# A change to a kernel

A Trainium2 kernel in raw Bass. Each change is traced through the code before it is run; then its result is given, and at the end why.

## The inputs

From the reference program:

~~~python
D_MODEL = 1024
BATCH = 1
SEQ = 1024
DEPTH = 1
GRID_W = 64
CTX_LEN = 256
N_MIXERS = 4
EPS = 1e-6
N_MOD = 6
FNET_GROUPS = 4
FNET_GROUP_DIM = D_MODEL // FNET_GROUPS
NA_HEADS = 16
NA_HEAD_DIM = D_MODEL // NA_HEADS
NA_WIN_ROWS = 8
NA_WIN_COLS = 16
SG_CHUNK = 128
SG_GROUPS = 4
SG_DIM = D_MODEL
SG_GROUP_DIM = SG_DIM // SG_GROUPS
ATT_HEADS = 16
ATT_KV_HEADS = 4
ATT_GROUP = ATT_HEADS // ATT_KV_HEADS
ATT_HEAD_DIM = D_MODEL // ATT_HEADS
ATT_Q_BLOCK = 128
ROPE_THETA = 10000.0
FFN_DIM = 2816
FFN_CONV = 3
DEPTH_2 = 2
ROPE_BASE = 10000.0
NORM_EPS = 1e-6
MLA_HEADS = D_MODEL // 128
MLA_QK_NOPE = 128
MLA_QK_ROPE = 64
MLA_V_DIM = 128
MLA_Q_LORA = 3 * D_MODEL // 8
MLA_KV_LORA = D_MODEL // 8
ATTN_Q_BLOCK = 128
POOL_WINDOWS = (2, 4, 8, 16)
POOL_GROUPS = len(POOL_WINDOWS)
POOL_GROUP_DIM = D_MODEL // POOL_GROUPS
MIX_A = MLA_HEADS * MLA_V_DIM
MIX_B = POOL_GROUPS * POOL_GROUP_DIM
EVEN_MIX = MIX_A + MIX_B
EVEN_IN = EVEN_SPLITS[-1] + EVEN_MIX
RET_DK = 256
def setup_inputs(seed=0):
    out = dict(first_inputs(seed))
    for name, value in second_inputs(seed + 1).items():
        if name != "x":
            out[name + "_2"] = value
    return out
def setup_inputs(seed=0):
    import zlib
    import numpy as np
    out = dict(_drawn_inputs(seed))
    spreads = {}
    factors = {'b_mod': 3.636,
     'g_norm_mix': 8.0,
     'g_norm_ffn': 6.438,
     'b_ffn_conv': 8.0,
     'a_q_norm_g_2': 8.0,
     'a_kv_norm_g_2': 8.0,
     'a_pool_scale_2': 4.788,
     'r_norm_g_2': 2.993,
     'r_gn_g_2': 6.817}
    for name, (base, spread) in spreads.items():
        noise = np.random.default_rng([zlib.crc32(name.encode()), seed]).standard_normal(out[name].shape)
        drawn = base * np.exp(spread * noise) if base else spread * noise
        out[name] = jnp.asarray(drawn.astype(out[name].dtype))
    for name, factor in factors.items():
        out[name] = (out[name] * factor).astype(out[name].dtype)
    return out
~~~

## The kernel

This version passes the check below. Parts that the changes do not touch are left out, as marked.

~~~python
from contextlib import ExitStack
import numpy as np
import concourse.bass as bass
from concourse import mybir
F32 = mybir.dt.float32
F32R = mybir.dt.float32r
I32 = mybir.dt.int32
ALU = mybir.AluOpType
ACT = mybir.ActivationFunctionType
AX_X = mybir.AxisListType.X
P = 128
D = 1024
L = 1024
KT = D // P
HALF = 512
EPS = 1e-6
FNET_G, FNET_C = 4, 256
FFN = 2816
FFN_T = FFN // P
Q_LORA, KV_LORA = 384, 128
HEADS, NOPE, ROPE, VDIM = 8, 128, 64, 128
ATT_SCALE = float((NOPE + ROPE) ** -0.5)
POOL_G, POOL_C = 4, 256
MIX = 2048
R_HEADS, R_DK, R_DV = 4, 256, 512
IB = 256
MASK_W = 2 * L - P
N_DFT, N_CDFT, N_FNET = 16, 1, KT
N_FFN = FFN_T // 2 * 6
N_A1 = 5 + KT + POOL_G
N_A2 = HEADS
N_MIX = MIX // P * 2
N_R2 = R_HEADS * 8
COUNTS = [N_DFT, N_CDFT, N_FNET, N_FFN, N_A1, N_A2, N_MIX, N_R2, N_MIX]
B_DFT, B_CDFT, B_FNET, B_FFN, B_A1, B_A2, B_A3, B_R2, B_R3, N_PANELS = [sum(COUNTS[:i]) for i in range(10)]
_COLS = [("c", KT), ("b_mod", 48), ("g_mix", KT), ("g_ffn", KT), ("conv", 3 * FFN_T), ("b_conv", FFN_T),
# ... lines 37 to 39 left out
COL = {}
N_COL = 0
# ... lines 42 to 44 left out
TWO_PI = 2.0 * np.pi
# ... lines 46 to 48 left out
ROUND = 1.5 * 2.0 ** 23
PI_IN = float(np.nextafter(np.float32(np.pi), np.float32(0)))
NORM_T = [KT, KT, KT, 3, 1, KT, KT]
NORM_N = [D, D, D, Q_LORA, KV_LORA, D, D]
SPLIT_T = [KT, KT, 3, 1, KT, KT]
def pool_window(g):
    return 2 << g
def pool_levels(g):
    out, lo, hi = [], 0, L
    for lv in range(g, -1, -1):
        a, b = (1, 0) if lv == 0 else (1 << (lv - 1), 1 << (lv - 1))
        out.append((a, b, lo, hi))
        lo, hi = lo - a, hi + b
    return out[::-1]
def edge_cols(g):
    at = COL["edge"] + sum(pool_window(q) - 1 for q in range(g))
    w = pool_window(g)
    return at, w // 2, w // 2 - 1
def pool_out(q):
    return (q // 2 + 1) % 2
def build(nc, xt_d, x_d, pan_d, wm_d, par_d, pos_d, ident_d, diff_d, out_d):
    ctx = ExitStack()
    with ctx:
        def place(name, shape, dt, at):
            with ExitStack() as s:
                if at:
                    s.enter_context(nc.sbuf_tensor(f"under_{name}", [P, at // 4], F32))
                return s.enter_context(nc.sbuf_tensor(name, shape, dt))
        def sem(name):
            return ctx.enter_context(nc.semaphore(name))
        K = 1024
        stage = place("stage", [P, 2, D], F32, 0)
        wh = place("wh", [P, 2, D], F32R, 8 * K)
        wl = place("wl", [P, 2, D], F32R, 16 * K)
        x = place("x", [P, KT, L], F32, 24 * K)
        hh = place("hh", [P, KT, L], F32R, 56 * K)
        hl = place("hl", [P, KT, L], F32R, 88 * K)
        par = place("par", [P, N_COL], F32, 120 * K)
        modc = place("modc", [P, 48], F32, 120 * K + 1200)
        s1 = place("s1", [P, KT], F32, 120 * K + 1392)
        s2 = place("s2", [P, KT], F32, 120 * K + 1424)
        sh2x = place("sh2x", [P, KT], F32, 120 * K + 1456)
        silu_c = place("silu_c", [P, KT], F32, 120 * K + 1488)
        rr = place("rr", [P, 8, KT], F32, 120 * K + 1520)
        stat = place("stat", [P, 64], F32, 120 * K + 1776)
        lgam = place("lgam", [P, 40], F32, 120 * K + 2032)
        ident = place("ident", [P, P], F32, 120 * K + 2192)
        ones = place("ones", [P, P], F32, 120 * K + 2704)
        rb = place("rb", [P, L], F32, 124 * K)
        trig_a = place("trig_a", [P, L], F32, 128 * K)
        sqb = place("sqb", [P, 2, L], F32, 132 * K)
        nacc = place("nacc", [P, L], F32, 140 * K)
        diag = place("diag", [P, KT, P], F32, 144 * K)
        tt = place("tt", [P, 2, L], F32, 148 * K)
        WMC = 384
        wm = place("wm", [P, 2, KT * WMC], F32, 124 * K)
        macc = place("macc", [P, 6 * D], F32, 148 * K)
        pq = place("pq", [P, 16, HALF], F32, 172 * K)
        pqh = place("pqh", [P, 2, 2, D], F32R, 124 * K)
        pql = place("pql", [P, 2, 2, D], F32R, 140 * K)
        zt = place("zt", [P, 2, L], F32, 156 * K)
        vs = place("vs", [P, HALF], F32, 164 * K)
        posi = place("posi", [P, L], I32, 172 * K)
        posf = place("posf", [P, L], F32, 176 * K)
        ang = place("ang", [P, L], F32, 180 * K)
        turns = place("turns", [P, L], F32, 203 * K + 512)
        hidh = place("hidh", [P, 2, 2, L], F32R, 164 * K)
        hidl = place("hidl", [P, 2, 2, L], F32R, 180 * K)
        gbuf = place("gbuf", [P, L + 2], F32, 132 * K)
        conv = place("conv", [P, L], F32, 137 * K)
        act_g = place("act_g", [P, L], F32, 141 * K)
        hid = place("hid", [P, L], F32, 145 * K)
        cqh = place("cqh", [P, 3, L], F32R, 24 * K)
        cql = place("cql", [P, 3, L], F32R, 36 * K)
        ckh = place("ckh", [P, 1, L], F32R, 48 * K)
        ckl = place("ckl", [P, 1, L], F32R, 52 * K)
        krh = place("krh", [P, L], F32R, 156 * K)
        krl = place("krl", [P, L], F32R, 160 * K)
        cqf = place("cqf", [P, 4, L], F32, 164 * K)
        dh = place("dh", [P, 2, L], F32R, 164 * K)
        dl = place("dl", [P, 2, L], F32R, 172 * K)
        PADW = L + 16
        ub = [place(f"ub{i}", [P, PADW], F32, 180 * K + i * 4160) for i in range(4)]
        kt_t = place("kt_t", [P, L], F32, 180 * K + 4 * 4160)
        ks_t = place("ks_t", [P, L], F32, 180 * K + 4 * 4160 + 4096)
        yp = place("yp", [P, 2, L], F32, 180 * K + 4 * 4160)
        qnh = place("qnh", [P, 2, L], F32R, 56 * K)
        qnl = place("qnl", [P, 2, L], F32R, 64 * K)
        qrh = place("qrh", [P, 2, L], F32R, 72 * K)
        qrl = place("qrl", [P, 2, L], F32R, 80 * K)
        knh = place("knh", [P, 2, L], F32R, 88 * K)
        knl = place("knl", [P, 2, L], F32R, 96 * K)
        vvh = place("vvh", [P, 2, L], F32R, 104 * K)
        vvl = place("vvl", [P, 2, L], F32R, 112 * K)
        prob = place("prob", [P, 4, L], F32, 132 * K)
        osb = place("osb", [P, 2, 256], F32, 148 * K)
        rt = place("rt", [P, 2, HALF], F32, 150 * K)
        pth = place("pth", [P, 2, KT, 256], F32R, 164 * K)
        ptl = place("ptl", [P, 2, KT, 256], F32R, 180 * K)
        rs_t = place("rs_t", [P, 2, HALF], F32, 196 * K)
        rf_t = place("rf_t", [P, 2, HALF], F32, 200 * K)
        ybuf = place("ybuf", [P, 2, 2, L], F32, 132 * K)
        sg = place("sg", [P, L], F32, 196 * K)
        yg = place("yg", [P, L], F32, 200 * K)
        vrh = place("vrh", [P, KT, R_DV], F32R, 24 * K)
        vrl = place("vrl", [P, KT, R_DV], F32R, 40 * K)
        rqh = place("rqh", [P, 2, L], F32R, 132 * K)
        rql = place("rql", [P, 2, L], F32R, 140 * K)
        rkh = place("rkh", [P, 2, L], F32R, 148 * K)
        rkl = place("rkl", [P, 2, L], F32R, 156 * K)
        rph = place("rph", [P, KT, IB], F32R, 164 * K)
        rpl = place("rpl", [P, KT, IB], F32R, 172 * K)
        cos_r = place("cos_r", [P, L], F32, 187 * K + 512)
        sin_r = place("sin_r", [P, L], F32, 191 * K + 512)
        mask = place("mask", [P, MASK_W], F32, 180 * K)
        rta = place("rta", [P, 4, HALF], F32, 195 * K + 512)
        mtmp = place("mtmp", [P, MASK_W], F32, 195 * K + 512)
        rsm = place("rsm", [P, 2, IB], F32, 124 * K)
        roa = place("roa", [P, IB], F32, 126 * K)
        rinv = place("rinv", [P, IB], F32, 127 * K)
        rsq = place("rsq", [P, 2, IB], F32, 128 * K)
        rstd = place("rstd", [P, IB], F32, 130 * K)
        ro = place("ro", [P, 4, IB], F32, 203 * K + 512)
        ps = ctx.enter_context(nc.psum_tensor("ps", [P, 8, HALF], F32))
        xs_d = nc.dram_tensor("x_spill", (P, KT, L), F32).ap()
        y_d = nc.dram_tensor("y_spill", (16, P, L), F32).ap()
        panel_in = [sem("panel_in0"), sem("panel_in1")]
        w_hi, w_ready, w_used = sem("w_hi"), sem("w_ready"), sem("w_used")
        wm_in = [sem("wm_in0"), sem("wm_in1")]
        xt_in = [sem(f"xt_in{i}") for i in range(4)]
        par_in, ident_in, x_in, pos_in = sem("par_in"), sem("ident_in"), sem("x_in"), sem("pos_in")
        ones_set, zero_set, c_ready = sem("ones_set"), sem("zero_set"), sem("c_ready")
        row_ss, row_std, row_inv, xh_done, xl_done = [sem(n) for n in ("row_ss", "row_std", "row_inv", "xh_done", "xl_done")]
        mod_step, pq_ev, mod_mm, mod_ready, mod_s = [sem(n) for n in ("mod_step", "pq_ev", "mod_mm", "mod_ready", "mod_s")]
        pq_scaled, pq_hi, pq_lo, c_mm, v_copied, z_ev, z_hi, z_lo = [
            sem(n) for n in ("pq_scaled", "pq_hi", "pq_lo", "c_mm", "v_copied", "z_ev", "z_hi", "z_lo")]
        pos_float, trig_step, trig_sin = sem("pos_float"), sem("trig_step"), sem("trig_sin")
        fnet_ev = sem("fnet_ev")
        nm_sq, nm_acc, nm_ss, nm_std, nm_r, nm_dg, nm_rb, nm_rbs = [
            sem(n) for n in ("nm_sq", "nm_acc", "nm_ss", "nm_std", "nm_r", "nm_dg", "nm_rb", "nm_rbs")]
        sp_t, sp_hi, sp_lo = sem("sp_t"), sem("sp_hi"), sem("sp_lo")
        g_ev, cv_step, silu_done, hid_done, hid_hi, hid_lo, dn_mm, dn_ev = [
            sem(n) for n in ("g_ev", "cv_step", "silu_done", "hid_done", "hid_hi", "hid_lo", "dn_mm", "dn_ev")]
        x3_done, spilled = sem("x3_done"), sem("spilled")
        a_ev, pw_mm, kr_dve, kr_act, pool_step, pool_d, pool_hi, pool_lo = [
            sem(n) for n in ("a_ev", "pw_mm", "kr_dve", "kr_act", "pool_step", "pool_d", "pool_hi", "pool_lo")]
        yp_out = [sem("yp_out0"), sem("yp_out1")]
        aux_mm, aux_ev, ax_hi, rope_shift, rope_sum, rope_hi, rope_lo = [
            sem(n) for n in ("aux_mm", "aux_ev", "ax_hi", "rope_shift", "rope_sum", "rope_hi", "rope_lo")]
        sc_mm, row_max, row_bias, exp_done, sum_inv, prob_ok, tp_mm, tp_hi, tp_lo = [
            sem(n) for n in ("sc_mm", "row_max", "row_bias", "exp_done", "sum_inv", "prob_ok", "tp_mm", "tp_hi", "tp_lo")]
        o_out = [sem("o_out0"), sem("o_out1")]
        y_in = [sem("y_in0"), sem("y_in1")]
        diff_in, gam_step, gam_exp, mask_step, mask_exp = [
            sem(n) for n in ("diff_in", "gam_step", "gam_exp", "mask_step", "mask_exp")]
        r_ev, r_sum, r_hi, r_lo, v_sum, v_mean, v_hi, v_lo = [
            sem(n) for n in ("r_ev", "r_sum", "r_hi", "r_lo", "v_sum", "v_mean", "v_hi", "v_lo")]
        s_mm, s_ev, p_hi, p_lo, o_mm, o_ev, o_sq, o_acc, var_mm, var_std, var_inv, o_normed, r_out = [
            sem(n) for n in ("s_mm", "s_ev", "p_hi", "p_lo", "o_mm", "o_ev", "o_sq", "o_acc", "var_mm", "var_std",
                             "var_inv", "o_normed", "r_out")]
        done = sem("done")
        block = ctx.enter_context(nc.Block())
        def col(name, i=0, n=1):
            return par[:, COL[name] + i:COL[name] + i + n]
        def slot_of(panel):
            return panel % 2
        @block.sync
        def _(sp):
            for n in range(N_DFT):
                if n >= 2:
                    sp.wait_ge(w_ready, n - 1)
                sp.dma_start(stage[:, n % 2], pan_d[n]).then_inc(panel_in[n % 2], 16)
                if n >= 2:
                    sp.wait_ge(mod_step, KT * (n - 1))
                sp.dma_start(wm[:, n % 2], wm_d[n]).then_inc(wm_in[n % 2], 16)
            with sp.Fori(N_DFT // 2, N_PANELS // 2) as i:
                for j in range(2):
                    sp.wait_ge(w_ready, 2 * i + j - 1)
                    sp.dma_start(stage[:, j], pan_d[bass.ds(2 * i + j, 1)].rearrange("a p n -> p (a n)")
                                 ).then_inc(panel_in[j], 16)
            sp.wait_ge(done, 16 * KT)
        @block.gpsimd
        def _(pool):
            def split(n, j, landed):
                pool.wait_ge(panel_in[j], landed)
                nc.gpsimd.tensor_copy(wh[:, j], stage[:, j]).then_inc(w_hi, 1)
                pool.wait_ge(w_hi, n + 1)
                nc.gpsimd.tensor_tensor(wl[:, j], stage[:, j], wh[:, j].bitcast(F32),
                                        ALU.subtract).then_inc(w_ready, 1)
            for j in range(2):
                split(j, j, 16)
            with pool.Fori(1, N_PANELS // 2) as i:
                for j in range(2):
                    pool.wait_ge(w_used, 2 * i + j - 1)
                    split(2 * i + j, j, 16 * i + 16)
        nb = [sum(NORM_T[:m]) for m in range(len(NORM_T))]
        sb = [sum(SPLIT_T[:q]) for q in range(len(SPLIT_T))]
        x_tiles = [x[:, k] for k in range(KT)]
        u_panel = [B_A1 + 5 + q + (q >= 4) + (q >= 6) for q in range(KT)]
        u_unit = [5 + q + 2 * (q >= 4) + 2 * (q >= 6) for q in range(KT)]
        pw_panel = [B_A1 + n for n in (9, 12, 15, 16)]
        pw_unit = [9, 13, 17, 19]
        def pv_unit(h, j, last):
            return 8 + 12 * h + j + (8 if j >= 2 and not last else 0)
        def pv_count(h, j, last):
            return 7 + 11 * h + j + 1 + (7 if j >= 2 and not last else 0)
        def proj_unit(h):
            return 0 if isinstance(h, int) and h == 0 else 12 * h - 2
        N_MC = MIX // P // 2
        @block.tensor
        def _(pe):
            def mm3(out, a_hi, a_lo, b_hi, b_lo, first, last):
                nc.tensor.matmul(out, a_hi, b_lo, start=first, stop=False)
                nc.tensor.matmul(out, a_lo, b_hi, start=False, stop=False)
                return nc.tensor.matmul(out, a_hi, b_hi, start=False, stop=last)
            def linear(slot, bank, rhs_hi, rhs_lo, tiles=KT, blk=0, width=P):
                for h in range(2):
                    for k in range(tiles):
                        c = (blk + k) * P
                        last = mm3(ps[:width, bank + h], wh[:, slot, c:c + width], wl[:, slot, c:c + width],
                                   rhs_hi(k)[:, h * HALF:(h + 1) * HALF], rhs_lo(k)[:, h * HALF:(h + 1) * HALF],
                                   k == 0, k == tiles - 1)
                return last
            def norm_sums(m):
                pe.wait_ge(nm_acc, nb[m] + NORM_T[m])
                for t in range(KT):
                    last = nc.tensor.matmul(ps[:, 7, t:t + 1], nacc[:, t * P:(t + 1) * P], ones[:, 0:1],
                                            start=True, stop=True)
                last.then_inc(nm_ss, 1)
            def norm_spread(s):
                pe.wait_ge(nm_dg, KT * (s + 1))
                if s:
                    pe.wait_ge(nm_rbs, s)
                for t in range(KT):
                    last = nc.tensor.matmul(ps[:, 5 + t // 4, (t % 4) * P:(t % 4 + 1) * P], ones[:], diag[:, t],
                                            start=True, stop=True)
                last.then_inc(nm_rb, 1)
            def wait_split(q):
                pe.wait_ge(sp_lo, sb[q] + SPLIT_T[q])
            h_hi, h_lo = (lambda k: hh[:, k]), (lambda k: hl[:, k])
            for f0 in (0, 4):
                for t in range(KT):
                    n = f0 * 2 + t
                    pe.wait_ge(w_ready, n + 1)
                    if f0 == 0:
                        pe.wait_ge(xl_done, t + 1)
                    for f in range(4):
                        for c in range(2):
# ... lines 297 to 300 left out
                            last = mm3(ps[:, 2 * f + c], hh[:, t, a], hl[:, t, a], wh[:, n % 2, b], wl[:, n % 2, b],
                                       t == 0, t == KT - 1)
                    last.then_inc(w_used, 1)
            pe.wait_ge(mod_step, N_DFT * KT)
            pe.wait_ge(ones_set, 1)
# ... lines 306 to 310 left out
            sc = slot_of(B_CDFT)
            pe.wait_ge(w_ready, B_CDFT + 1)
            for n in range(KT):
                g, m = n // 2, n % 2
# ... lines 315 to 325 left out
                for k in range(2):
                    blk = slice((m * 2 + k) * P, (m * 2 + k + 1) * P)
                    last = mm3(ps[:, 6 + n % 2, 0:2], wh[:, sc, blk], wl[:, sc, blk],
                               pqh[:, g % 2, k, HALF:HALF + 2], pql[:, g % 2, k, HALF:HALF + 2], k == 0, k == 1)
                last.then_inc(w_used if n == KT - 1 else c_mm, 1)
            pe.wait_ge(z_lo, KT)
            with pe.Fori(0, KT // 2) as i:
                for j in range(2):
                    pe.wait_ge(w_ready, B_FNET + 1 + 2 * i + j)
                    pe.wait_ge(fnet_ev, 2 * i + j + 1)
                    linear(slot_of(B_FNET + j), 2 * j, h_hi, h_lo).then_inc(w_used, 1)
            norm_sums(0)
            norm_spread(0)
            wait_split(0)
            def up(c, base, first=False):
                for q in range(2):
                    T = 2 * c + q
                    for v in range(2):
                        pe.wait_ge(w_ready, base + 2 * q + v + 1)
                        if not (first and q == 0):
                            pe.wait_ge(hid_done if v else g_ev, T)
                        linear(slot_of(B_FFN + 2 * q + v), 2 * v, h_hi, h_lo).then_inc(w_used, 1)
            def down(c, par_c, base, slot0, Tb=0):
                pe.wait_ge(hid_lo, Tb + 2 * c + 2)
                for m in range(KT):
                    d, mm = m // 4, m % 4
                    if mm == 0:
                        pe.wait_ge(w_ready, base + d + 1)
                    pe.wait_ge(dn_ev, dn_base + 8 * c + m + 1)
                    last = linear((slot0 + d) % 2, 4 + 2 * (m % 2), lambda k: hidh[:, par_c, k],
                                  lambda k: hidl[:, par_c, k], tiles=2, blk=2 * mm)
                    last.then_inc(w_used if mm == 3 else dn_mm, 1)
            dn_base = 0
            up(0, B_FFN, first=True)
# ... lines 360 to 370 left out
            def a1_unit(n, panel, **kw):
                if n >= 2:
                    pe.wait_ge(a_ev, n - 1)
                return linear(slot_of(panel), 2 * (n % 2), **kw)
            def a1_panel(n, panel):
                pe.wait_ge(w_ready, panel + 1)
                a1_unit(n, panel, rhs_hi=h_hi, rhs_lo=h_lo).then_inc(w_used, 1)
            def pool_mix(g):
                pe.wait_ge(w_ready, pw_panel[g] + 1)
                pe.wait_ge(pool_lo, 2 * g + 2)
                for m in range(2):
                    a1_unit(pw_unit[g] + m, pw_panel[g], rhs_hi=lambda k: dh[:, k], rhs_lo=lambda k: dl[:, k],
                            tiles=2, blk=2 * m).then_inc(w_used if m else pw_mm, 1)
            for n in range(5):
                a1_panel(n, B_A1 + n)
# ... lines 386 to 404 left out
            def bank_of(a):
                if not (isinstance(a, int) and a < 2):
                    pe.wait_ge(aux_ev, a - 1)
            def project(h, b):
                a0 = proj_unit(h)
                slot = slot_of(B_A2 + b)
                pe.wait_ge(w_ready, B_A2 + 1 + h)
                for u in range(8):
                    kind, f = u // 2, u % 2
# ... lines 414 to 424 left out
                    else:
                        c = slice(7 * P, 8 * P)
                        for t in range(4):
                            at = slice((4 * f + t) * P, (4 * f + t + 1) * P)
                            last = mm3(out[:, t * P:(t + 1) * P], ckh[:, 0, at], ckl[:, 0, at],
                                       wh[:, slot, c], wl[:, slot, c], True, True)
                    last.then_inc(w_used if u == 7 else aux_mm, 1)
            def scores(h, b, t):
                pe.wait_ge(exp_done, 8 * h + t + 1)
                q = slice(t * P, (t + 1) * P)
                for f in range(2):
                    out = ps[:, 2 * (t % 2) + f]
                    key = slice(f * HALF, (f + 1) * HALF)
                    mm3(out, qnh[:, b, q], qnl[:, b, q], knh[:, b, key], knl[:, b, key], True, False)
                    last = mm3(out, qrh[:ROPE, b, q], qrl[:ROPE, b, q], krh[:ROPE, key], krl[:ROPE, key], False, True)
                last.then_inc(sc_mm, 1)
            def turn_probs(h, t):
                pe.wait_ge(prob_ok, 8 * h + t + 1)
                pe.wait_ge(tp_lo, 8 * h + t + 1)
                for k in range(KT):
                    last = nc.tensor.transpose(ps[:, 4 + k // 4, (k % 4) * P:(k % 4 + 1) * P],
                                               prob[:, t % 4, k * P:(k + 1) * P], ident[:])
                last.then_inc(tp_mm, 1)
            def attend(h, b, j, last_head):
                pe.wait_ge(tp_lo, 8 * h + 2 * j + 3)
                bank_of(pv_unit(h, j, last_head))
                for k in range(KT):
                    v = slice(k * P, (k + 1) * P)
                    last = mm3(ps[:, 6 + j % 2, 0:256], vvh[:, b, v], vvl[:, b, v], pth[:, j % 2, k], ptl[:, j % 2, k],
                               k == 0, k == KT - 1)
                last.then_inc(aux_mm, 1)
# ... lines 456 to 478 left out
            def gate(c, base, Tb, first=False):
                for q in range(2):
                    pe.wait_ge(w_ready, base + q + 1)
                    if not first:
                        pe.wait_ge(silu_done, Tb + 2 * c + q - 1)
                    linear(q, 2 * q, h_hi, h_lo).then_inc(w_used, 1)
            def mix(f, B):
                nonlocal dn_base
                Tb, dn_base = FFN_T + 16 * f, 8 * (FFN_T // 2 + N_MC * f)
                gate(0, B, Tb, first=True)
                with pe.Fori(0, N_MC // 2 - 1) as i:
                    for cc in range(2):
                        c = 2 * i + cc
                        gate(c + 1, B + 2 + 4 * c, Tb)
                        down(c, cc, B + 4 + 4 * c, 0, Tb)
                gate(N_MC - 1, B + 4 * N_MC - 6, Tb)
                down(N_MC - 2, 0, B + 4 * N_MC - 4, 0, Tb)
                down(N_MC - 1, 1, B + 4 * N_MC - 2, 0, Tb)
# ... lines 497 to 517 left out
            def r_values(h, ib):
                if ib == 0:
                    pe.wait_ge(v_lo, 8 * h + 8)
                else:
                    pe.wait_ge(o_ev, 16 * h + 4 * ib)
                for j in range(KT):
                    pe.wait_ge(p_lo, 32 * h + 8 * ib + j + 1)
                    for m in range(4):
                        v = slice(m * P, (m + 1) * P)
                        last = mm3(ps[:, 4 + m, 0:IB], vrh[:, j, v], vrl[:, j, v], rph[:, j], rpl[:, j],
                                   j == 0, j == KT - 1)
                last.then_inc(o_mm, 1)
            def r_variance(h, ib):
                pe.wait_ge(o_acc, 16 * h + 4 * ib + 4)
                nc.tensor.matmul(ps[:, 3, 0:IB], ones[:], roa[:], start=True, stop=True).then_inc(var_mm, 1)
            with pe.Fori(0, R_HEADS) as h:
# ... lines 534 to 537 left out
                for n in range(4):
                    pe.wait_ge(w_ready, base + n + 1)
                    linear(n % 2, 2 * n, h_hi, h_lo).then_inc(w_used, 1)
                for n in range(4):
                    pe.wait_ge(w_ready, base + 4 + n + 1)
                    for t in range(KT):
                        if n == 0:
                            pe.wait_ge(r_ev, 4 * h + (2 if t < 4 else 4))
                        tok = slice(t * P, (t + 1) * P)
                        for kk in range(2):
                            c = slice(kk * R_DV, (kk + 1) * R_DV)
                            last = mm3(ps[:, t], hh[:, 2 * n + kk, tok], hl[:, 2 * n + kk, tok],
                                       wh[:, n % 2, c], wl[:, n % 2, c], n + kk == 0, n + kk == 4)
                    last.then_inc(w_used, 1)
                pe.wait_ge(r_lo, 8 * h + 8)
                r_scores(h, 0)
# ... lines 554 to 565 left out
        def _(act):
            def copy(out, in_, **kw):
                return nc.scalar.activation(out, in_, ACT.Copy, **kw)
            def norm_squares(m, src):
                for k in range(NORM_T[m]):
                    if k >= 2:
                        act.wait_ge(nm_acc, nb[m] + k - 1)
                    nc.scalar.activation(sqb[:, k % 2], src[k], ACT.Square).then_inc(nm_sq, 1)
            def norm_std(m):
                act.wait_ge(nm_ss, m + 1)
                nc.scalar.activation(stat[:, 0:KT], ps[:, 7, 0:KT], ACT.Sqrt, bias=stat[:, 60:61],
                                     scale=1.0 / NORM_N[m]).then_inc(nm_std, 1)
            def norm_bring(s):
                act.wait_ge(nm_rb, s + 1)
                copy(rb[:].rearrange("p (a n) -> p a n", a=2), ps[:, 5:7]).then_inc(nm_rbs, 1)
            def split_hi(q, dst, shift=None):
                for k in range(SPLIT_T[q]):
                    act.wait_ge(sp_t, sb[q] + k + 1)
                    if shift is None:
                        copy(dst(k), tt[:, k % 2]).then_inc(sp_hi, 1)
                    else:
                        nc.scalar.activation(dst(k), tt[:, k % 2], ACT.Identity, bias=shift(k)).then_inc(sp_hi, 1)
# ... lines 588 to 610 left out
            for f0 in (0, 4):
                act.wait_ge(w_used, 2 * f0 + KT)
                for f in range(4):
                    for c in range(2):
                        copy(pq[:, 2 * (f0 + f) + c], ps[:, 2 * f + c]).then_inc(pq_ev, 1)
            def pq_split(f):
                act.wait_ge(pq_scaled, 3 * (f + 1))
                if f >= 4:
                    act.wait_ge(c_mm, 2 * (f // 2) - 2)
                copy(pqh[:, f // 2 % 2, f % 2], pq[:, 2 * f:2 * f + 2].rearrange("p a n -> p (a n)")).then_inc(pq_hi, 1)
            def v_copy(n):
                if n == KT - 1:
                    act.wait_ge(w_used, B_CDFT + 1)
                else:
                    act.wait_ge(c_mm, n + 1)
                if n >= 1:
                    act.wait_ge(z_ev, n)
                copy(vs[:], ps[:, 2 * (n % 3) + 1]).then_inc(v_copied, 1)
            def z_hi_copy(n):
                act.wait_ge(z_ev, n + 1)
                copy(hh[:, n], zt[:, n % 2]).then_inc(z_hi, 1)
# ... lines 632 to 652 left out
            def ffn_act(c, base, first=False):
                for q in range(2):
                    T = 2 * c + q
                    act.wait_ge(w_used, base + 2 * q + 1)
                    if not (first and q == 0):
                        act.wait_ge(cv_step, 3 * T)
                    copy(gbuf[:, 1:L + 1].rearrange("p (a n) -> p a n", a=2), ps[:, 0:2]).then_inc(g_ev, 1)
                    act.wait_ge(cv_step, 3 * T + 3)
                    nc.scalar.activation(act_g[:], conv[:], ACT.Silu).then_inc(silu_done, 1)
                    act.wait_ge(hid_done, T + 1)
                    yield T, q
            def ffn_hi(T, q, par_c):
                copy(hidh[:, par_c, q], hid[:]).then_inc(hid_hi, 1)
# ... lines 666 to 669 left out
            with act.Fori(1, FFN_T // 4) as i:
                for cc in range(2):
                    at = B_FFN - 2 + 12 * i + 6 * cc
                    for T, q in ffn_act(2 * i + cc, at):
                        act.wait_ge(w_used, at)
                        ffn_hi(T, q, cc)
            at = B_FFN - 2 + 6 * (FFN_T // 2 - 1)
            for T, q in ffn_act(FFN_T // 2 - 1, at):
                act.wait_ge(w_used, at)
                ffn_hi(T, q, 0)
            act.wait_ge(dn_ev, 2 + 8 * (FFN_T // 2))
# ... lines 681 to 689 left out
            def bring(n, panel, out, **kw):
                act.wait_ge(w_used, panel + 1)
                copy(out.rearrange("p (a n) -> p a n", a=2), ps[:, 2 * (n % 2):2 * (n % 2) + 2], **kw).then_inc(a_ev, 1)
            def bring_u(q):
                if q >= 2:
                    act.wait_ge(pool_lo, q - 1)
                bring(u_unit[q], u_panel[q], ub[q % 2][:, 8:8 + L])
            def pool_hi_copy(q):
                act.wait_ge(pool_d, q + 1)
                if q >= 2:
                    act.wait_ge(w_used, pw_panel[q // 2 - 1] + 1)
                copy(dh[:, q % 2], ub[2 + pool_out(q)][:, 8:8 + L]).then_inc(pool_hi, 1)
            def pool_store(g):
                for m in range(2):
                    if m == 0:
                        act.wait_ge(pw_mm, g + 1)
                    if g:
                        act.wait_ge(yp_out[m], 16 * g)
                    bring(pw_unit[g] + m, pw_panel[g] + m - 1, yp[:, m], scale=col("pool_scale", 2 * g + m))
                    act.wait_ge(a_ev, pw_unit[g] + m + 1)
                    act.dma_start(y_d[8 + 2 * g + m], yp[:, m]).then_inc(yp_out[m], 16)
# ... lines 711 to 747 left out
            def project_act(h, b, m0):
                def hi(u, dst, panel=None):
                    if panel is None:
                        act.wait_ge(aux_mm, m0 + u + 1)
                    else:
                        act.wait_ge(w_used, panel)
                    copy(dst[:, b, (u % 2) * HALF:(u % 2 + 1) * HALF], ps[:, 6 + u % 2]).then_inc(ax_hi, 1)
                def shift(f):
                    act.wait_ge(aux_ev, proj_unit(h) + 3 + f)
                    copy(rs_t[:ROPE, f], rt[ROPE:, f]).then_inc(rope_shift, 1)
                def rot_hi(f):
                    act.wait_ge(rope_sum, 2 * h + f + 1)
                    copy(qrh[:ROPE, b, f * HALF:(f + 1) * HALF], rf_t[:ROPE, f]).then_inc(rope_hi, 1)
# ... lines 761 to 770 left out
            def exp_row(h, t):
                act.wait_ge(row_bias, 8 * h + t + 1)
                act.wait_ge(tp_mm, 8 * h + t + 1)
                nc.scalar.activation(prob[:, t % 4].rearrange("p (a n) -> p a n", a=2),
                                     ps[:, 2 * (t % 2):2 * (t % 2) + 2], ACT.Exp, bias=stat[:, 28 + t % 4:29 + t % 4],
                                     scale=ATT_SCALE, accum_out=stat[:, 48 + t % 4:49 + t % 4]).then_inc(exp_done, 1)
            def turned_hi(h, t):
                j = t // 2
                act.wait_ge(tp_mm, 8 * h + t + 5)
                act.wait_ge(aux_mm, 11 * h + 6 + j)
                copy(pth[:, j % 2, :, (t % 2) * P:(t % 2 + 1) * P],
                     ps[:, 4:6].rearrange("p a (b n) -> p (a b) n", n=P)).then_inc(tp_hi, 1)
            def store_o(h, j, last_head):
                act.wait_ge(aux_ev, pv_unit(h, j, last_head) + 1)
                dst = y_d[h] if isinstance(h, int) else y_d[bass.ds(h, 1)].rearrange("a p n -> p (a n)")
                act.dma_start(dst[:, j * 256:(j + 1) * 256], osb[:, j % 2]).then_inc(o_out[j % 2], 16)
# ... lines 787 to 806 left out
            head_act(HEADS - 2, 0)
            act.wait_ge(w_used, B_A3)
            act.dma_start(x[:], xs_d).then_inc(x_in, 16)
            head_act(HEADS - 1, 1, last_head=True)
# ... lines 811 to 816 left out
            def gate_act(c, b, base, Tb, used=None):
# ... lines 818 to 821 left out
                for q in range(2):
                    T = 2 * c + q
                    act.wait_ge(w_used, base + q + 1)
                    act.wait_ge(hid_done, Tb + T)
                    nc.scalar.activation(sg[:].rearrange("p (a n) -> p a n", a=2), ps[:, 2 * q:2 * q + 2],
                                         ACT.Silu).then_inc(silu_done, 1)
                    act.wait_ge(hid_done, Tb + T + 1)
                    if used is not None:
                        act.wait_ge(w_used, used)
                    copy(hidh[:, b, q], yg[:]).then_inc(hid_hi, 1)
            def mix_act(f, B):
                Tb = FFN_T + 16 * f
                gate_act(0, 0, B, Tb)
                gate_act(1, 1, B + 2, Tb)
                with act.Fori(1, N_MC // 2) as i:
                    for cc in range(2):
                        at = B - 2 + 8 * i + 4 * cc
                        gate_act(2 * i + cc, cc, at, Tb, used=at)
                act.wait_ge(dn_ev, 2 + 8 * (FFN_T // 2 + N_MC * (f + 1)))
# ... lines 841 to 854 left out
            def r_probs_hi(h, ib):
                act.wait_ge(o_mm, 4 * h + ib)
                for j in range(KT):
                    act.wait_ge(s_ev, 32 * h + 8 * ib + j + 1)
                    copy(rph[:, j], rsm[:, j % 2]).then_inc(p_hi, 1)
            act.wait_ge(trig_sin, 3)
            with act.Fori(0, R_HEADS) as h:
# ... lines 862 to 866 left out
                for u in range(4):
                    dst, f = (rqh, rkh)[u // 2], u % 2
                    for m in range(2):
                        act.wait_ge(r_sum, 8 * h + 2 * u + m + 1)
                        copy(dst[:, m, f * HALF:(f + 1) * HALF], rta[:, 2 * m]).then_inc(r_hi, 1)
                act.wait_ge(w_used, base + 8)
                act.wait_ge(r_lo, 8 * h + 8)
                for t in range(KT + 1):
# ... lines 875 to 883 left out
                for ib in range(L // IB):
# ... lines 885 to 899 left out
                    act.dma_start(y_d[bass.ds(4 * h, 4)].rearrange("a p n -> p a n")[:, :, ib * IB:(ib + 1) * IB],
                                  ro[:]).then_inc(r_out, 16)
            act.wait_ge(w_used, B_R3)
            act.wait_ge(o_mm, 4 * R_HEADS)
            act.dma_start(x[:], xs_d).then_inc(x_in, 16)
# ... lines 905 to 913 left out
        def _(dve):
            V = nc.vector
            spread = [0]
            def lo_of(out, value, hi):
                return V.tensor_tensor(out, value, hi.bitcast(F32), ALU.subtract)
            def norm_add(m):
                for k in range(NORM_T[m]):
                    dve.wait_ge(nm_sq, nb[m] + k + 1)
                    if k == 0:
                        V.tensor_copy(nacc[:], sqb[:, 0]).then_inc(nm_acc, 1)
                    else:
                        dve.wait_ge(nm_acc, nb[m] + k)
                        V.tensor_tensor(nacc[:], nacc[:], sqb[:, k % 2], ALU.add).then_inc(nm_acc, 1)
            def norm_invert(m):
                dve.wait_ge(nm_std, m + 1)
                V.reciprocal(rr[:, m], stat[:, 0:KT]).then_inc(nm_r, 1)
                dve.wait_ge(nm_r, m + 1)
            def norm_diag(m):
                if spread[0]:
                    dve.wait_ge(nm_dg, KT * spread[0])
                spread[0] += 1
                for t in range(KT):
                    V.tensor_scalar(diag[:, t], ident[:], rr[:, m, t:t + 1], None, ALU.mult).then_inc(nm_dg, 1)
            def split(q, src, scale, dst, shift=None):
                for k in range(SPLIT_T[q] + 1):
                    if k < SPLIT_T[q]:
                        if sb[q] + k >= 2:
                            dve.wait_ge(sp_lo, sb[q] + k - 1)
                        V.scalar_tensor_tensor(tt[:, k % 2], src(k), scale(k), rb[:], ALU.mult,
                                               ALU.mult).then_inc(sp_t, 1)
                    if k:
                        j = k - 1
                        dve.wait_ge(sp_hi, sb[q] + j + 1)
                        if shift is None:
                            lo_of(dst(j)[1], tt[:, j % 2], dst(j)[0]).then_inc(sp_lo, 1)
                        else:
                            V.scalar_tensor_tensor(dst(j)[1], tt[:, j % 2], shift(j), dst(j)[0].bitcast(F32),
                                                   ALU.add, ALU.subtract).then_inc(sp_lo, 1)
            h_dst = lambda k: (hh[:, k], hl[:, k])
            dve.sem_inc(fnet_ev, 2)
# ... lines 954 to 966 left out
            with dve.Fori(0, N_DFT // 2) as i:
                for j in range(2):
                    dve.wait_ge(wm_in[j], 16 * i + 16)
                    out = macc[:, bass.ds((2 * i + j) * WMC, WMC)]
                    for k in range(KT):
# ... lines 972 to 974 left out
                        else:
                            dve.wait_ge(mod_step, (2 * i + j) * KT + k)
                            V.scalar_tensor_tensor(out, w, silu_c[:, k:k + 1], out, ALU.mult,
                                                   ALU.add).then_inc(mod_step, 1)
            dve.wait_ge(mod_mm, 1)
            V.tensor_tensor(modc[:], ps[:, 7, 0:48], col("b_mod", 0, 48), ALU.add).then_inc(mod_ready, 1)
            dve.wait_ge(mod_ready, 1)
            V.scalar_tensor_tensor(s1[:], modc[:, 8:16], 1.0, col("g_mix", 0, KT), ALU.add, ALU.mult).then_inc(mod_s, 1)
            V.scalar_tensor_tensor(s2[:], modc[:, 32:40], 1.0, col("g_ffn", 0, KT), ALU.add, ALU.mult).then_inc(mod_s, 1)
            V.tensor_scalar(sh2x[:], modc[:, 0:8], L / 512.0, None, ALU.mult).then_inc(mod_s, 1)
            dve.wait_ge(mod_s, 3)
            dve.wait_ge(pq_ev, 16)
            def pq_scale(f):
                for c in range(2):
                    V.tensor_scalar(pq[:, 2 * f + c], pq[:, 2 * f + c], s1[:, f:f + 1], None,
                                    ALU.mult).then_inc(pq_scaled, 1)
                dve.wait_ge(pq_scaled, 3 * f + 1)
                V.tensor_tensor(pq[:, 2 * f, 0:1], pq[:, 2 * f, 0:1], sh2x[:, f:f + 1], ALU.add).then_inc(pq_scaled, 1)
            def pq_low(f):
                dve.wait_ge(pq_hi, f + 1)
                lo_of(pql[:, f // 2 % 2, f % 2], pq[:, 2 * f:2 * f + 2].rearrange("p a n -> p (a n)"),
                      pqh[:, f // 2 % 2, f % 2]).then_inc(pq_lo, 1)
            def z_make(n):
                dve.wait_ge(v_copied, n + 1)
                if n >= 2:
                    dve.wait_ge(z_lo, n - 1)
                u, b = ps[:, 2 * (n % 3)], n % 2
                V.tensor_tensor(zt[:, b, 1:HALF], u[:, 1:HALF], vs[:, 1:HALF], ALU.subtract)
                V.tensor_tensor(zt[:, b, L - 1:HALF:-1], u[:, 1:HALF], vs[:, 1:HALF], ALU.add)
                V.tensor_copy(zt[:, b, 0:1], u[:, 0:1])
                V.tensor_copy(zt[:, b, HALF:HALF + 1], ps[:, 6 + n % 2, 0:1]).then_inc(z_ev, 1)
            def z_low(n):
                dve.wait_ge(z_hi, n + 1)
                lo_of(hl[:, n], zt[:, n % 2], hh[:, n]).then_inc(z_lo, 1)
# ... lines 1009 to 1025 left out
                def then(ins):
                    ins.then_inc(trig_step, 1)
                    step[0] += 1
                    dve.wait_ge(trig_step, step[0])
# ... lines 1030 to 1039 left out
            angles(col("inv_a"), col("turn_a"), col("rad_a"), 0)
            V.tensor_scalar(ang[:], ang[:], -PI_IN, None, ALU.max).then_inc(trig_step, 1)
            dve.wait_ge(x_in, 16)
            with dve.Fori(0, KT // 2) as i:
                for j in range(2):
                    dve.wait_ge(w_used, B_FNET + 1 + 2 * i + j)
                    xm = x[:, bass.ds(2 * i + j, 1)].rearrange("p a (b n) -> p (a b) n", b=2)
                    V.scalar_tensor_tensor(xm, ps[:, 2 * j:2 * j + 2], modc[:, bass.ds(16 + 2 * i + j, 1)], xm,
                                           ALU.mult, ALU.add).then_inc(fnet_ev, 1)
            dve.wait_ge(ident_in, 16)
            norm_add(0)
# ... lines 1051 to 1056 left out
            def hidden(c, base, par_c, first=False):
                for q in range(2):
                    T = 2 * c + q
                    tap = lambda j: par[:, bass.ds(COL["conv"] + j * FFN_T + T, 1)]
                    dve.wait_ge(g_ev, T + 1)
                    V.tensor_scalar(conv[:], gbuf[:, 1:L + 1], tap(1), par[:, bass.ds(COL["b_conv"] + T, 1)],
                                    ALU.mult, ALU.add).then_inc(cv_step, 1)
                    dve.wait_ge(cv_step, 3 * T + 1)
                    V.scalar_tensor_tensor(conv[:], gbuf[:, 0:L], tap(0), conv[:], ALU.mult,
                                           ALU.add).then_inc(cv_step, 1)
                    dve.wait_ge(cv_step, 3 * T + 2)
                    V.scalar_tensor_tensor(conv[:], gbuf[:, 2:L + 2], tap(2), conv[:], ALU.mult,
                                           ALU.add).then_inc(cv_step, 1)
                    dve.wait_ge(silu_done, T + 1)
                    dve.wait_ge(w_used, base + 2 * q + 2)
                    if not (first and q == 0):
                        dve.wait_ge(hid_lo, T)
# ... lines 1074 to 1078 left out
            def add_down(c, base, mm_base, gate=None):
                for m in range(KT):
                    d, mm = m // 4, m % 4
                    if mm == 3:
                        dve.wait_ge(w_used, base + d + 1)
                    else:
                        dve.wait_ge(dn_mm, mm_base + 6 * c + 3 * d + mm + 1)
# ... lines 1086 to 1088 left out
                    if gate is None:
                        V.tensor_tensor(xm, out, xm, ALU.add).then_inc(dn_ev, 1)
                    else:
                        V.scalar_tensor_tensor(xm, out, gate(m), xm, ALU.mult, ALU.add).then_inc(dn_ev, 1)
            dn_base = 0
            gt2 = lambda m: modc[:, 40 + m:41 + m]
# ... lines 1095 to 1138 left out
                def then(ins):
                    ins.then_inc(pool_step, 1)
                    pstep[0] += 1
                    dve.wait_ge(pool_step, pstep[0])
# ... lines 1143 to 1176 left out
                def low(u, hi_n, hi_t, lo_t):
                    dve.wait_ge(ax_hi, 6 * h + hi_n)
                    f = slice((u % 2) * HALF, (u % 2 + 1) * HALF)
                    lo_of(lo_t[:, b, f], ps[:, 6 + u % 2], hi_t[:, b, f]).then_inc(aux_ev, 1)
# ... lines 1181 to 1201 left out
            def row_maximum(h, t):
                dve.wait_ge(sc_mm, 8 * h + t + 1)
                m, n = stat[:, 24 + t % 4:25 + t % 4], stat[:, 28 + t % 4:29 + t % 4]
                V.tensor_reduce(m, ps[:, 2 * (t % 2):2 * (t % 2) + 2].rearrange("p a n -> p (a n)"), AX_X,
                                ALU.max).then_inc(row_max, 1)
                dve.wait_ge(row_max, 8 * h + t + 1)
                V.tensor_scalar(n, m, -ATT_SCALE, None, ALU.mult).then_inc(row_bias, 1)
            def normalise(h, t):
                dve.wait_ge(exp_done, 8 * h + t + 3)
                r = stat[:, 52 + t % 4:53 + t % 4]
                V.reciprocal(r, stat[:, 48 + t % 4:49 + t % 4]).then_inc(sum_inv, 1)
                dve.wait_ge(sum_inv, 8 * h + t + 1)
                V.tensor_scalar(prob[:, t % 4], prob[:, t % 4], r, None, ALU.mult).then_inc(prob_ok, 1)
            def turned_lo(h, t):
                j = t // 2
                dve.wait_ge(tp_hi, 8 * h + t + 1)
                at = slice((t % 2) * P, (t % 2 + 1) * P)
                lo_of(ptl[:, j % 2, :, at], ps[:, 4:6].rearrange("p a (b n) -> p (a b) n", n=P),
                      pth[:, j % 2, :, at]).then_inc(tp_lo, 1)
            def bring_o(h, j, last_head):
                dve.wait_ge(aux_mm, pv_count(h, j, last_head))
                dve.wait_ge(o_out[j % 2], 16 * (2 * h + j // 2 + 1))
                V.tensor_copy(osb[:, j % 2], ps[:, 6 + j % 2, 0:256]).then_inc(aux_ev, 1)
# ... lines 1225 to 1255 left out
            def gate_dve(c, b, base, Tb, y_count):
                dve.wait_ge(y_in[b], y_count)
                for q in range(2):
                    T = 2 * c + q
                    dve.wait_ge(silu_done, Tb + T + 1)
                    dve.wait_ge(hid_lo, Tb + T)
                    V.tensor_tensor(yg[:], sg[:], ybuf[:, b, q], ALU.mult).then_inc(hid_done, 1)
                    dve.wait_ge(hid_hi, Tb + T + 1)
                    dve.wait_ge(hid_done, Tb + T + 1)
                    lo_of(hidl[:, b, q], yg[:], hidh[:, b, q]).then_inc(hid_lo, 1)
# ... lines 1266 to 1296 left out
            def then(ins):
                ins.then_inc(gam_step, 1)
                gstep[0] += 1
                dve.wait_ge(gam_step, gstep[0])
# ... lines 1301 to 1399 left out
    def put(*parts):
        pan[at[0]] = np.concatenate(parts, axis=1)
        at[0] += 1
    def cols(w, c0, k0=0, kn=KT, width=P):
        return np.concatenate([w[(k0 + k) * P:(k0 + k + 1) * P, c0:c0 + width] for k in range(kn)], axis=1)
    def down(w, c):
        for d in range(2):
            put(*[cols(w, (4 * d + m) * P, 2 * c, 2) for m in range(4)])
# ... lines 1408 to 1417 left out
    cc = np.cos(2 * np.pi * turn / FNET_C).astype(np.float32)
# ... lines 1419 to 1425 left out
    def up(c):
        for q in range(2):
            put(cols(w, (2 * c + q) * P))
            put(cols(w, FFN + (2 * c + q) * P))
# ... lines 1430 to 1445 left out
    def put_pool(g):
        put(cols(pw[g], 0, 0, 2), cols(pw[g], P, 0, 2), np.zeros((P, HALF), np.float32))
# ... lines 1448 to 1461 left out
    def mix(w_gate, w_out):
        def gate(c):
            for q in range(2):
                put(cols(w_gate, (2 * c + q) * P))
        gate(0)
        for c in range(MIX // P // 2 - 1):
            gate(c + 1)
            down(w_out, c)
        down(w_out, MIX // P // 2 - 1)
# ... lines 1471 to 1486 left out
    def put(name, v, i=0):
        v = np.asarray(v, np.float32).reshape(-1, P).T
        t[:, COL[name] + i:COL[name] + i + v.shape[1]] = v
# ... lines 1490 to 1517 left out
def kernel(**inputs):
# ... lines 1519 to 1534 left out
    args = [nc.dram_tensor(k, v.shape, mybir.dt.from_np(v.dtype), kind="ExternalInput").ap() for k, v in arrays.items()]
    out = nc.dram_tensor("out", (P, KT, L), F32, kind="ExternalOutput").ap()
# ... lines 1537 to 1541 left out
~~~

## The check

Each version is built for the chip and then run in the instruction-level simulator with its race detector on. The run must end, and the outputs must be finite and agree with the reference within bounds. A version can fail by a data race, a semaphore race, a deadlock, NaN or inf, wrong values, a read of memory that it has not written, or a refusal by the build. The simulator fills memory that was never written with NaN and refuses most reads of bytes that still belong to an earlier tile.

## Change 1, to the kernel above

~~~diff
--- before.py
+++ after.py
@@ -231,7 +231,7 @@
         def _(pool):
             def split(n, j, landed):
                 pool.wait_ge(panel_in[j], landed)
-                nc.gpsimd.tensor_copy(wh[:, j], stage[:, j]).then_inc(w_hi, 1)
+                nc.gpsimd.tensor_tensor(wh[:, j], stage[:, j], stage[:, j], ALU.max).then_inc(w_hi, 1)
                 pool.wait_ge(w_hi, n + 1)
                 nc.gpsimd.tensor_tensor(wl[:, j], stage[:, j], wh[:, j].bitcast(F32),
                                         ALU.subtract).then_inc(w_ready, 1)
~~~

### Trace

1. The diff has one hunk, in `split` on the GpSimd queue. `nc.gpsimd.tensor_copy(wh[:, j], stage[:, j])` becomes `nc.gpsimd.tensor_tensor(wh[:, j], stage[:, j], stage[:, j], ALU.max)`. The output is still `wh[:, j]`, [128, 1024] float32r, and the increment is still `w_hi` by 1. `stage[:, j]`, [128, 1024] float32, is now named as both inputs. No PSUM bank, allocation, wait or loop bound is touched.

2. Is the value the same? The maximum of v and v is v for every finite v, and GpSimd elementwise arithmetic in fp32 keeps an fp32 value through a maximum. A zero keeps a zero value whichever sign is chosen. The panels come from host arrays and are finite in what is printed. So the number reaching the output stage is `stage`, as it was for the copy.

3. Does the output still become the float32r high part? `wh` is declared F32R, and conversion belongs to the output dtype. The next line already writes F32R from two F32 inputs with `tensor_tensor` on this same engine: `wl[:, j]` from `stage[:, j]` and `wh[:, j].bitcast(F32)`. That gives the new instruction the same operand dtypes and shapes as an existing one. Even if the two opcodes rounded a last bit differently, `wl` is computed from the stored `wh`, so the sum of high and low still follows `stage`, and `mm3` uses the pair. The split corrects itself.

4. Is the operand set legal? Both inputs are SBUF, 128 partitions starting at partition 0, unit step, 4-byte aligned: `stage` sits at byte 0 and `wh` at 8 K, each slot 4096 bytes. No PSUM operand reaches GpSimd. The Trainium skill's GPSIMD Engine Reference lists max among the elementwise work that this engine can do at about half VectorE speed, so it is a matter of cost. The two inputs name the same bytes, and both only read. The output at 8 K to 16 K overlaps neither.

5. Prologue by hand. For n = 0, j = 0: wait `panel_in[0]` >= 16, max writes wh slot 0, `w_hi` becomes 1. The queue then waits `w_hi` >= 1, and the subtract reads wh slot 0, writes wl slot 0 and makes `w_ready` 1. For n = 1 the same happens with `panel_in[1]` >= 16, `w_hi` 2 and `w_ready` 2. The read after write on GpSimd is therefore held by completion, not by queue order.

6. Middle trip, i = 5. For j = 0, n = 10: the queue waits `w_used` >= 9, so the matmuls on panel 8, the last user of slot 0, have completed. Then `panel_in[0]` must reach 16 * 5 + 16 = 96, the sixth landing in slot 0 (panels 0, 2, 4, 6, 8, 10). `w_hi` must reach 11, its exact new value. For j = 1, n = 11 needs `w_used` >= 10 and `panel_in[1]` >= 96.

7. Last trip, i = N_PANELS // 2 - 1. The j = 1 panel is n = N_PANELS - 1, and its wait on `w_used` is N_PANELS - 2. The counts have the same form, and each instruction still increments once, so nothing is short.

8. Can the DMA overwrite `stage` while the doubled read is under way? The refill for panel n waits `w_ready` >= n - 1, which is the subtract of panel n - 2. That subtract follows the wait on `w_hi`, which needs the max to have completed. Both reads through the new instruction are over before the refill.

9. Is there a write-after-read hazard on `wh`? Matmuls read it after `w_ready` >= panel + 1 and release it by `w_used`. The pool-side wait `2 * i + j - 1` stands in front of `split`, so it covers the max as it covered the copy. The unseen matmul lines were not altered, nor were the bytes they read.

10. Does slower execution matter? A two-input GpSimd instruction costs about 2.6 cycles per element, so 1024 elements take some 2.2 us per panel. It can also contend with VectorE over the shared ports, but the lock blocks one side only until the other instruction ends. All users wait on counts, so a delay moves no access past its guard and makes no cycle.

11. Weighing it: no value, count, byte range or ordering changes. The riskiest new access is the second read of `stage[:, j]` against the next panel's DMA, closed by `sp.wait_ge(w_ready, 2 * i + j - 1)` together with `pool.wait_ge(w_hi, n + 1)`. What remains is a small chance that the build refuses max on this engine with an F32R output; the adjacent subtract of the same form argues against it. The forecast is a pass.

Verdict before the run: it passes the check (chance of passing: 93 in 100).

### Result

The version was refused by the build.

~~~text
AssertionError: tensor_tensor on nc.gpsimd: max with in0 dt.float32, in1 dt.float32 and out dt.float32r has no Pool-engine datapath: with a floating-point out the Pool engine runs only pow, or add, subtract and mult on floating-point inputs (neuron-cc: NCC_IBIR766 "the Pool engine only supports pow/add/subtract/mult for float TensorTensor", or NCC_IXCG966 / NCC_IXCG083 when in0 is a 32- or 64-bit integer); use nc.vector.tensor_tensor
  line 1537, in kernel: build(nc, *args, out)
  line 230, in build: @block.gpsimd
  line 239, in _: split(j, j, 16)
  line 234, in split: nc.gpsimd.tensor_tensor(wh[:, j], stage[:, j], stage[:, j], ALU.max).then_inc(w_hi, 1)
~~~

## Why change 1 failed

Another version passed the same check. Against the failing version:

~~~diff
--- before.py
+++ after.py
@@ -92,6 +92,7 @@
         rr = place("rr", [P, 8, KT], F32, 120 * K + 1520)
         stat = place("stat", [P, 64], F32, 120 * K + 1776)
         lgam = place("lgam", [P, 40], F32, 120 * K + 2032)
+        nothing = place("nothing", [P, 1], F32, 120 * K + 3216)
         ident = place("ident", [P, P], F32, 120 * K + 2192)
         ones = place("ones", [P, P], F32, 120 * K + 2704)
         rb = place("rb", [P, L], F32, 124 * K)
@@ -173,7 +174,7 @@
         xs_d = nc.dram_tensor("x_spill", (P, KT, L), F32).ap()
         y_d = nc.dram_tensor("y_spill", (16, P, L), F32).ap()
         panel_in = [sem("panel_in0"), sem("panel_in1")]
-        w_hi, w_ready, w_used = sem("w_hi"), sem("w_ready"), sem("w_used")
+        nothing_set, w_hi, w_ready, w_used = sem("nothing_set"), sem("w_hi"), sem("w_ready"), sem("w_used")
         wm_in = [sem("wm_in0"), sem("wm_in1")]
         xt_in = [sem(f"xt_in{i}") for i in range(4)]
         par_in, ident_in, x_in, pos_in = sem("par_in"), sem("ident_in"), sem("x_in"), sem("pos_in")
@@ -231,10 +232,12 @@
         def _(pool):
             def split(n, j, landed):
                 pool.wait_ge(panel_in[j], landed)
-                nc.gpsimd.tensor_tensor(wh[:, j], stage[:, j], stage[:, j], ALU.max).then_inc(w_hi, 1)
+                nc.gpsimd.tensor_tensor(wh[:, j], stage[:, j], nothing[:].to_broadcast([P, D]), ALU.add).then_inc(w_hi, 1)
                 pool.wait_ge(w_hi, n + 1)
                 nc.gpsimd.tensor_tensor(wl[:, j], stage[:, j], wh[:, j].bitcast(F32),
                                         ALU.subtract).then_inc(w_ready, 1)
+            nc.gpsimd.memset(nothing[:], 0.0).then_inc(nothing_set, 1)
+            pool.wait_ge(nothing_set, 1)
             for j in range(2):
                 split(j, j, 16)
             with pool.Fori(1, N_PANELS // 2) as i:
~~~

The message names the instruction: `nc.gpsimd.tensor_tensor(wh[:, j], stage[:, j], stage[:, j], ALU.max)`. The inputs are `dt.float32` and the output is `dt.float32r`, a floating-point output. The rule comes from the message: with such an output the Pool engine's `tensor_tensor` runs only pow, or add, subtract and mult on floating-point inputs. Max is in neither group, so the build stops at the first unrolled call, `split(j, j, 16)`. No semaphore count or address plays a part.

The passing version keeps the instruction on GpSimd and uses `ALU.add` with `nothing[:].to_broadcast([P, D])` as the second input. Add is on the message's list, and adding zero leaves the value of a finite `stage` element unchanged, so the high part is still made from `stage`. This cures the fault rather than silencing the check, because the refused operation is gone.

The new operand is sound in the printed code. `ones` ends at 2704 + 512 = 3216, where `nothing` begins; its 4 bytes end at 3220, below `rb` at offset 4096 from the same base of `120 * K`. The `memset` writes it, and `pool.wait_ge(nothing_set, 1)` stands before the first read.

On a chip. The build refuses this version, so no program exists and nothing reaches a chip.

The trace in hindsight. Step 4 went wrong. It took the GPSIMD Engine Reference's row "Elementwise add/mul/max on a tile" as proof that max is legal there. That row steers such work to VectorE and gives GpSimd's cost; it promises no dtype and operation pair. If it is read as saying that float max runs on GpSimd, the page and the message disagree, and the message decides the build.

Step 2 rested on the same assumption: the arithmetic of a maximum is as it says, but its statement that GpSimd carries an fp32 value through one is false here, since the message gives this instruction no Pool-engine datapath.

Step 3 compared dtypes and shapes with the adjacent `ALU.subtract` and left the operation out of the comparison. Step 11 did name the right risk, a refusal of max with an F32R output, but dismissed it by the same subtract, which the message lists as allowed. The printed diff showed what was new: the only printed GpSimd `tensor_tensor` before the change uses `ALU.subtract`, so nothing printed vouched for `ALU.max` on that engine.

The counts in steps 5 to 9 hold on a recount, including `w_used` 9 and `panel_in[0]` 96 at i = 5. They had no bearing on the result.

To carry over. When a change puts a new ALU operation into a GpSimd `tensor_tensor`, check the operation together with the input and output dtypes: by this message a floating-point output allows only pow, or add, subtract and mult on floating-point inputs. A neighbour with the same dtypes but another operation proves nothing about it.
